# A change to a kernel

A Trainium2 kernel in raw Bass. Each change is traced through the code before it is run; then its result is given, and at the end why.

## The inputs

From the reference program:

~~~python
D_MODEL = 1024
BATCH = 1
SEQ = 256
DEPTH = 2
GRID_W = 64
CTX_LEN = 256
EPS = 1e-6
F32 = jnp.float32
MLA_HEADS = 4
MLA_Q_RANK = 256
MLA_KV_RANK = 128
MLA_NOPE = 64
MLA_ROPE = 32
MLA_V = 64
MLA_QK = MLA_NOPE + MLA_ROPE
Q_BLOCK = 128
ROPE_BASE = 10000.0
HG_HEADS = 4
HG_DK = 64
HG_DV = 64
ML_HEADS = 4
ML_DK = 64
ML_DV = 64
RT_HEADS = 4
RT_DK = 64
RT_DV = 64
CHUNK = 64
N_BRANCH = 4
BRANCH_W = 256
D_FF = 4 * D_MODEL
IN_SIZES = (
    MLA_Q_RANK, MLA_KV_RANK, MLA_ROPE,
    HG_HEADS * HG_DK, HG_HEADS * HG_DV, HG_HEADS * HG_DK, HG_HEADS * HG_DK, HG_HEADS * HG_DV,
    ML_HEADS * ML_DK, ML_HEADS * ML_DK, ML_HEADS * ML_DV, ML_HEADS * ML_DV, 4 * ML_HEADS,
    RT_HEADS * RT_DK, RT_HEADS * RT_DK, RT_HEADS * RT_DV, RT_HEADS * RT_DV,
    N_BRANCH * D_MODEL,
)
IN_WIDTH = sum(IN_SIZES)
kernel_name = 'hybrid_mla_hgrn2_mlstm_retention_dit'
~~~

The reference program's inputs, by name, type and shape:

~~~text
x: float32 [1, 256, 1024]
c: float32 [1, 1024]
ctx: float32 [1, 256, 1024]
c_ctx: float32 [1024]
w_mod: float32 [2, 1024, 6144]
b_mod: float32 [2, 6144]
norm1_g: float32 [2, 1024]
norm2_g: float32 [2, 1024]
w_in: float32 [2, 1024, 7856]
mla_qa_g: float32 [2, 256]
mla_kva_g: float32 [2, 128]
w_uq: float32 [2, 256, 384]
w_ukv: float32 [2, 128, 512]
mla_qn_g: float32 [2, 96]
mla_kn_g: float32 [2, 96]
hg_lb_raw: float32 [2, 256]
hg_norm_g: float32 [2, 64]
ml_gate_b: float32 [2, 16]
ml_norm_g: float32 [2, 64]
rt_decay_logit: float32 [2, 2, 4]
rt_norm_g: float32 [2, 64]
w_branch: float32 [2, 4, 256, 1024]
w_out: float32 [2, 1024, 1024]
w_ff1: float32 [2, 1024, 4096]
w_ff2: float32 [2, 4096, 1024]
~~~

## The kernel

This version passes the check below. Parts that the changes do not touch are left out, as marked.

~~~python
from contextlib import ExitStack
import concourse.bass as bass
from concourse import mybir
ALU = mybir.AluOpType
ACT = mybir.ActivationFunctionType
F32 = mybir.dt.float32
F32R = mybir.dt.float32r
BF16 = mybir.dt.bfloat16
U16 = mybir.dt.uint16
AX_X = mybir.AxisListType.X
P = 128
D = 1024
# ... lines 13 to 21 left out
ROTATING = 6
# ... lines 23 to 25 left out
IN_COLS = {
    "ql": (0, 256), "kv": (256, 416),
    "hq": (416, 672), "hv": (672, 928), "hff": (928, 1184), "hfb": (1184, 1440), "hg": (1440, 1696),
# ... lines 29 to 46 left out
    def at(self, event):
        return self.sem, self.reached.get(event, 1)
# ... lines 49 to 69 left out
FIRST = 4
FIRST_TILES = [(name, j) for name in ("hff", "hfb") for j in range(2)]
# ... lines 72 to 75 left out
PARTED = [("in", n) for n in ("hff", "hfb", "hv", "hg", "mq", "mk", "mv", "mo", "rq", "rk", "rv", "rg")]
# ... lines 77 to 102 left out
def weight_plan():
    plan = []
    for l in range(DEPTH):
        for n in ("hff", "hfb", "hq", "hv", "hg", "mq", "mk", "mv", "mo", "rq", "rk", "rv", "rg"):
# ... lines 107 to 131 left out
TB = {"mf": (0, 512), "mb": (512, 1024), "pair": (1024, 1024 + 6 * 128)}
NTB = 1792
NTR = 4 * 512 + 512
def build(nc, io, reached):
    with ExitStack() as ctx:
        def sb(name, cols, dt=F32):
            return ctx.enter_context(nc.sbuf_tensor(name, [P, cols], dt))
# ... lines 139 to 145 left out
        pair_mask = tb[:, TB["pair"][0]:TB["pair"][1]].bitcast(U16)
# ... lines 147 to 176 left out
        PS = [ctx.enter_context(nc.psum_tensor(f"ps{b}", [P, T], F32)) for b in range(ROTATING + 2)]
# ... lines 178 to 244 left out
        GP = sb("GP", 256)[:, :].rearrange("p (s g) -> p s g", s=4)
# ... lines 246 to 267 left out
        product = signal("product")
# ... lines 269 to 275 left out
        s_first = [signal(f"first_modulation_loaded{i}") for i in range(2 * FIRST)]
# ... lines 277 to 279 left out
        s_mod = signal("modulation")
# ... lines 281 to 361 left out
        def bank_of(name):
            return PS[banks.get(name, 0)]
# ... lines 364 to 374 left out
        def _(pe):
            turn = [0]
            holder = {}
            def bank(name, fixed=None):
                b = ROTATING + fixed if fixed is not None else turn[0] % ROTATING
# ... lines 380 to 386 left out
                return PS[b]
# ... lines 388 to 427 left out
                    ps = bank(key)
                    for k in range(KD):
                        value_step(l, name, j, k, ps)
                else:
                    parted(key, l, ("in", name), j, M_HI, M_LO,
                           nt if name in ("hq", "hg", "mq", "mo", "rq", "rg", "ql") else T,
                           m=32 if (name, j) == ("kv", 1) else P)
            def gate_products(l):
                new_last[("in", l, "mo")] = ("mgp", l)
                pe.wait_ge(*s_ml.at(("mg", l)))
                ps = bank(("mgp", l))
                for k in range(KD):
                    for x in (M_HI, M_LO):
                        last = pe.matmul(ps[0:32, :], MG_W[:, k, :], x[:, k, :], start=(k == 0 and x is M_HI),
                                         stop=(k == KD - 1 and x is M_LO))
                last.then_inc(*product.up(("mgp", l)))
            def gate_columns(l):
                pe.wait_ge(*s_pa.at(("mgc", l)))
                ps = bank(("mg", l, 0))
                for i in range(4):
                    last = pe.matmul(ps[:, i * 16:(i + 1) * 16], SG[0:32, 0, i * P:(i + 1) * P], tab("sel16", 32),
                                     start=True, stop=True)
                last.then_inc(*product.up(("mg", l, 0)))
            def modulate_rows(ps, w, i, first, last_one):
                for k in range(KD):
                    c = 32 * (k % 4)
                    last = pe.matmul(ps[c:c + 32, 0:256], conditions(k, i), w[:, k, :],
                                     start=(first and k < 4), stop=(last_one and k >= 4))
                return last
            def modulation(key):
                pack = pack_of(key)
                i = key[2] - pack[1]
                w = weights(pe, key)[:, 0:2048].rearrange("p (k c) -> p k c", k=KD)
                ps = bank(("mrow", pack), fixed=1) if i == 0 else PS[ROTATING + 1]
                modulate_rows(ps, w, i, i == 0, key == pack_end(pack)).then_inc(*product.up(key))
                new_last[key] = key
            def modulation_columns(pack):
                n = pack[2]
                pe.wait_ge(*s_row.at(("row", pack)))
                ps = bank(("mcol", pack))
                for j in range(2):
# ... lines 469 to 474 stand in the diff
                ps = bank(("mrow", i), fixed=-2 + i % 2)
                for x in range(2):
                    pe.wait_ge(s_first[2 * i + x].sem, 16)
                    last = modulate_rows(ps, first_block(2 * i + x), x, x == 0, x == 1)
                last.then_inc(*product.up(("mrow", i)))
            def first_columns(i):
                pe.wait_ge(*s_row.at(("row", i)))
                ps = bank(("mcol", i), fixed=1)
                for j in range(2):
                    a = 256 * (i % 2) + j * P
                    last = pe.matmul(ps[:, 4 * j:4 * j + 4], SQ[:, 0, a:a + P], tab("sel")[:, 0:4], start=True, stop=True)
                last.then_inc(*product.up(("mcol", i)))
            def first_products(l):
# ... lines 488 to 496 stand in the diff
                        if k % 4 == 0:
# ... lines 498 to 505 stand in the diff
                        last = pe.matmul(ps[:, :], w_hi, M_LO[:, k, :], start=False, stop=(k == KD - 1))
# ... lines 507 to 514 stand in the diff
                    ps = bank(("ss", l, w, 0), fixed=0)
                    for k in range(1, KD, 2):
                        pe.wait_ge(*s_sum.at(("sum", l, w, k)))
                        last = pe.matmul(ps[:, 0:n], tab("ones"), ACC[:, k - 1, 0:n], start=(k == 1), stop=(k == KD - 1))
                    last.then_inc(*product.up(("ss", l, w, 0)))
                    return
                sums = [(s, slice(s * LAT, (s + 1) * LAT), bank(("ss", l, w, s), fixed=None if s else 0))
                        for s in range(n // LAT)]
                pe.wait_ge(*s_sum.at(("sum", l, w, KD - 2)))
                for s, a, ps in sums:
                    pe.matmul(ps[:, 0:LAT], tab("ones"), ACC[:, 0, a], start=True, stop=False)
                for s, a, ps in sums:
                    pe.wait_ge(*s_sq.at(("sq", l, w, KD - 1, s)))
                    pe.matmul(ps[:, 0:LAT], tab("ones"), ACC[:, KD - 1, a], start=False, stop=True)\
                        .then_inc(*product.up(("ss", l, w, s)))
            def spread(key, columns, nt, m=P):
                ps = bank(key)
                for s in range(nt):
                    last = pe.matmul(ps[0:m, s * P:(s + 1) * P], columns[:, s:s + 1].broadcast_to([P, m]),
                                     tab("ident"), start=True, stop=True)
                last.then_inc(*product.up(key))
            def merge(l, n, ms=range(KD)):
                nt = T if l == 0 else LAT
                last_round = 1 if l == 0 else 0
                for m in ms:
                    j, i = divmod(m, 2)
                    slot = weights(pe, ("gate", l, n, j))
                    wb = slot[:, 2048:2560].rearrange("p (k c) -> p k c", k=2)
                    parted(("gt", l, n, m), l, ("gate", n, j), i, M_HI, M_LO, nt)
                    if m == 0:
                        pe.wait_ge(*s_og.at(("og", n, l, last_round if n == ML else 1)))
                    dense(("br", l, n, m), wb, i * P, OUT[:, n % 2], 2, nt)
                    if i:
                        new_last[("gate", l, n, j)] = ("br", l, n, m)
                    else:
                        for key in extra(l, "gate", (n, j)):
                            modulation(key)
            def branch_turn(n, l, g):
                pe.wait_ge(*s_ov.at(("on", n, l, g)))
                ps = bank(("ot", n, l, g))
                for j in range(2):
                    for i in range(2):
# ... lines 557 to 580 left out
            def hgrn_level(l, L):
# ... lines 582 to 585 left out
                for j in range(HEADS // group):
                    pair = [bank(("hl", l, L, d, j)) for d in range(2)]
                    for i in range(8):
                        h, c = divmod(group * nch * j + i, nch)
                        for x in range(2 if L < 64 else 1):
                            for d, ps in enumerate(pair):
# ... lines 592 to 602 left out
            def hgrn_cross(l):
# ... lines 604 to 606 left out
                for j in range(2):
                    pair = [bank(("h128", l, j, d)) for d in range(2)]
                    for i in range(2):
                        for g in range(nseg):
                            o = (i * nseg + g) * P
                            for d, ps in enumerate(pair):
# ... lines 613 to 676 left out
            def mlstm_turn(l):
                for r, src in enumerate((GP, FP)):
# ... lines 679 to 683 left out
            def mlstm_scores(l, h):
# ... lines 685 to 688 left out
                pair = [bank(("lqk", l, h, b)) for b in range(2)]
                for i in range(2):
                    s = slice(i * P, (i + 1) * P)
                    for ps, k, q in ((pair[0], LK[near, j, s], LQ[near, j, 0:LAT]), (pair[1], LK2[far, j, s], LQ2[far, j, :])):
                        last = pe.matmul(ps[:, i * 256:(i + 1) * 256], k, q, start=True, stop=True)
                        if i:
                            last.then_inc(*product.up(("lqk", l, h, 0 if ps is pair[0] else 1)))
# ... lines 696 to 742 left out
            def retention_scores(l, j):
                for b in range(3 if l == 0 else 2):
                    pair = [bank(("rqk", l, 2 * j + e, b)) for e in range(2)]
                    q0 = LAT if b == 2 else 0
                    for i in range(2):
                        s = i if b == 0 else 2 + i
                        for e, ps in enumerate(pair):
# ... lines 750 to 848 left out
            def mla_output(l, j, g, n):
                pe.wait_ge(*s_aa.at(("pt", l, 2 * j + 1, g, 1)))
                ps = bank(("o", MLA, l, j), fixed=j) if g == 0 else PS[ROTATING + j]
# ... lines 852 to 862 left out
                    ps = bank(("rb", l, j))
                    for t in range(4 if l == 0 else 2):
                        g, i = divmod(t, 2)
                        for e in range(2):
                            c = 4 * i + 2 * j + e
                            last = pe.matmul(ps[64 * e:64 * e + 64, t * P:(t + 1) * P],
                                             asum[:, g, c:c + 1].broadcast_to([P, HD]), tab("ident"), start=True, stop=True)
                    last.then_inc(*product.up(("rb", l, j)))
            def ff_multiply(l, f):
                nt = T if l == 0 else LAT
                kind, _, b, *half = ff_block(l, f)
                kt, width = (KD, 256) if kind == "ff1" else (16, P)
                w_hi, w_lo = [w.rearrange("p (k c) -> p k c", k=kt) for w in ff_parts(l, f)]
                x_hi, x_lo = (H_HI, H_LO) if kind == "ff1" else (HID_HI, HID_LO)
                for j in range(width // P):
                    key = ff_product(l, f, j)
                    ps = bank(key)
                    c = slice(j * P, (j + 1) * P)
                    for k in range(kt):
                        if j == 0 and k % (kt // 2) == 0:
                            pe.wait_ge(*s_wlo.at((l, f, k // (kt // 2))))
                        if f % (2 * KD) == KD:
                            pe.wait_ge(*s_f2.at(("hid", l, 16 * half[0] + k)))
                        pe.matmul(ps[:, 0:nt], w_hi[:, k, c], x_hi[:, k, 0:nt], start=(k == 0), stop=False)
                        pe.matmul(ps[:, 0:nt], w_hi[:, k, c], x_lo[:, k, 0:nt], start=False, stop=False)
                        last = pe.matmul(ps[:, 0:nt], w_lo[:, k, c], x_hi[:, k, 0:nt], start=False, stop=(k == kt - 1))
                    last.then_inc(*product.up(key))
            def ff_first(l):
                nt = T if l == 0 else LAT
                tiles = [(f, j, bank(ff_product(l, f, j))) for f in range(2) for j in range(2)]
                for k in range(KD):
                    pe.wait_ge(*s_h.at(("h", l, 1, k)))
                    for f, j, ps in tiles:
                        w_hi, w_lo = [w.rearrange("p (k c) -> p k c", k=KD)[:, k, j * P:(j + 1) * P] for w in ff_parts(l, f)]
                        if j == 0 and k % 4 == 0:
                            pe.wait_ge(*s_wlo.at((l, f, k // 4)))
                        pe.matmul(ps[:, 0:nt], w_hi, H_HI[:, k, 0:nt], start=(k == 0), stop=False)
                        pe.matmul(ps[:, 0:nt], w_lo, H_HI[:, k, 0:nt], start=False, stop=False)
                    pe.wait_ge(*s_hl.at(("hl", l, k)))
                    for f, j, ps in tiles:
                        w_hi = ff_parts(l, f)[0].rearrange("p (k c) -> p k c", k=KD)[:, k, j * P:(j + 1) * P]
# ... lines 904 to 909 stand in the diff
                rounds = range(2 if l == 0 else 1)
                norm_sum(l, 0)
                if l == 0:
                    first_rows(0)
                first_products(l)
                def fill(tiles):
                    for name, j in tiles:
                        proj(l, name, j)
                        if j == (1 if name in VALUES else 0):
                            for key in extra(l, "in", name):
                                modulation(key)
                fill([("hq", 0), ("hq", 1)])
                fill([("hv", j) for j in range(4)])
                hgrn_self(l)
                fill(FILL[0])
                for L in LEVELS:
                    hgrn_level(l, L)
                    fill(FILL[L])
                hgrn_cross(l)
                fill(FILL[128])
                gate_products(l)
                fill([("rq", 0), ("rq", 1)])
                gate_columns(l)
                fill([("rk", 0), ("rk", 1)])
                mlstm_rows(l)
                hgrn_values(l)
                if l == 0:
                    modulation_columns(PACKS[0])
                mlstm_turn(l)
                for j in range(2):
                    proj(l, "rg", j)
                    if j == 0:
                        for i in range(2):
                            branch_sum(HG, l, i)
                merge(l, HG, [0, 1])
                mlstm(l)
                for j in range(2):
                    proj(l, "kv", j)
                for j in range(2):
                    proj(l, "ql", j)
                for g in rounds:
# ... lines 951 to 961 left out
                for n, (h, g) in enumerate(work):
                    if n + 1 < len(work):
                        mla_scores(l, *work[n + 1])
                    mla_values(l, h, g, n)
                    merge(l, RT, rt_fill(l, n))
                    if n + 1 == len(work):
                        mla_spread(l)
                    if h % 2:
                        mla_output(l, h // 2, g, n)
                merge(l, MLA)
                for b in range(4):
                    for j in range(2):
                        parted(("wo", l, 2 * b + j), l, ("out", b), j, A_HI, A_LO, nt,
                               "a" if b + j == 0 else None)
                        if l == 0 and b + j == 0:
                            modulation_columns(PACKS[2])
                    new_last[("out", l, b)] = ("wo", l, 2 * b + 1)
                norm_sum(l, 1)
                ff_first(l)
                for f in range(1, FF_STEPS):
                    if f > 1:
                        ff_multiply(l, f)
        @block.sync
        def _(sp):
            def load(n):
                key = plan[n]
                if n >= SLOTS and blocks_last:
                    last = blocks_last[plan[n - SLOTS]]
                    before = plan[n - SLOTS]
                    user = s_wlo if before[0] in ("ff1", "ff2") and last[0] in range(DEPTH) else product
                    if before[0] == "mod" and before[1:] in DOTS:
                        user = s_dot
                    sp.wait_ge(*user.at(last))
                base = (n % SLOTS) * SLOT
                for a, b, src in sources(key):
                    sp.dma_start(ring[:, base + a:base + b], src).then_inc(loaded[n % SLOTS].sem, 16)
            sp.dma_start(csv, io["c"]).then_inc(s_cond.sem, 16)
            for i in range(2):
                sp.dma_start(X[:, 4 * i:4 * i + 4], io["x"][:, 4 * i:4 * i + 4]).then_inc(s_input[i].sem, 16)
            def load_first(i):
                for x in range(2):
# ... lines 1003 to 1013 stand in the diff
                _, _, src = sources(plan[i])[0]
                sp.dma_start(ring[:, i * SLOT + 1024:i * SLOT + 2048], src[:, 1024:2048]).then_inc(loaded[i].sem, 16)
            load_first(3)
            load(2)
            sp.dma_start(tb[:, :], io["tables16"]).then_inc(s_masks.sem, 16)
            for n in range(3, len(plan)):
                load(n)
                if plan[n][0] == "gate" and plan[n][2:] == (HG, 1):
                    l = plan[n][1]
                    sp.wait_ge(*product.at(("o", HG, l, 1)))
                    sp.wait_ge(*s_hd.at(("early", l, 256)))
                    sp.dma_start(RTAB, io["tables_rt"]).then_inc(s_rtab.sem, 16)
                if plan[n] == ff_block(0, 2):
                    sp.wait_ge(*product.at(("wo", 0, KD - 1)))
                    sp.dma_start(crow, io["c_rows"]).then_inc(s_crow.sem, 16)
                if plan[n] == ("in", 1, "hq"):
                    for i, ks in enumerate((slice(0, 6), slice(6, KD))):
                        sp.wait_ge(*s_x.at(("x", 0, 1, ks.stop - 1)))
                        sp.dma_start(io["spill"][:, ks], X[:, ks, 0:LAT]).then_inc(s_spill[i].sem, 16)
                if plan[n][0] == "gate" and plan[n][2:] == (RT, 2):
                    l = plan[n][1]
                    sp.wait_ge(*s_og.at(("og", RT, l, 1)))
                    if l:
                        for i in range(2):
                            sp.wait_ge(s_spill[i].sem, 16)
                    sp.dma_start(XR[:, :, 0:LAT] if l else XR, io["spill"] if l else io["x"]).then_inc(s_xr.sem, 16)
                if plan[n][0] == "up":
                    sp.wait_ge(*s_og.at(("og", HG, plan[n][1], 1)))
                    sp.dma_start(unit(27)[0:QK], io["tables_mla"]).then_inc(s_atab.sem, 16)
            sp.wait_ge(*s_x.at(("x", DEPTH - 1, 1, KD - 1)))
            sp.dma_start(io["out"], X[:, :, 0:LAT]).then_inc(s_out.sem, 16)
            sp.wait_ge(s_out.sem, 16)
        @block.scalar
        def _(act):
            def square(l, w, k):
                n = T if (w == 0 or l == 0) else LAT
                if l == 0 and w == 0 and k % 4 == 0:
                    act.wait_ge(s_input[k // 4].sem, 16)
                if l > 0 or w > 0:
                    x = (l if w else l - 1, 0 if w else 1, k)
                    if k == KD - 1:
                        for s in range(n // LAT):
                            a = slice(s * LAT, (s + 1) * LAT)
                            act.wait_ge(*s_x.at(("x", *x) if (s + 1) * LAT == n else ("first", *x)))
                            act.activation(ACC[:, k, a], X[:, k, a], ACT.Square, scale=D ** -0.5)\
                                .then_inc(*s_sq.up(("sq", l, w, k, s)))
                        return
                    act.wait_ge(*s_x.at(("x", *x)))
                act.activation(ACC[:, k, 0:n], X[:, k, 0:n], ACT.Square, scale=D ** -0.5)\
                    .then_inc(*s_sq.up(("sq", l, w, k)))
            def norm(l, w):
                n = T if (w == 0 or l == 0) else LAT
                if w or l:
                    act.preload_act_table_set("natural_log_exp_and_others")
                if w == 0 and l:
                    part_high(l, ("in", "hff"))
                    part_high(l, ("in", "hfb"))
                for k in range(KD) if w or l == 0 else [KD - 1]:
                    if w == 1 and k in (0, 2, 4):
                        part_high(l, ("out", 1 + k // 2))
                    square(l, w, k)
                    if w == 1 and k in (4, 6):
                        split_high(l, k // 2 - 2)
                if l == 0 and w == 0:
                    act.preload_act_table_set("natural_log_exp_and_others")
                    act.wait_ge(s_tab.sem, 16)
                for s in range(1 if l == 0 and w == 0 else n // LAT):
                    ps = read(act, ("ss", l, w, s))
                    freed(("ss", l, w, s), "squares", ("ln", l, w, s))
                    a = slice(0, n) if l == 0 and w == 0 else slice(s * LAT, (s + 1) * LAT)
                    r = RS[:, 0, a]
                    act.activation(r, ps[:, 0:a.stop - a.start], ACT.Ln, bias=tab("eps")).then_inc(*s_sq.up(("ln", l, w, s)))
                    act.wait_ge(*s_sq.at(("ln", l, w, s)))
# ... lines 1087 to 1094 stand in the diff
                        if k == 0 and s + 1 < n // LAT:
                            act.wait_ge(*s_nrm.at(("first", l, w)))
                        else:
                            act.wait_ge(*s_nrm.at(("n", l, w, k)))
                        a = slice(s * LAT, (s + 1) * LAT)
                        last = act.activation(high[:, k, a], raw[:, k, a], ACT.Identity, bias=shift[:, k, s:s + 1])
# ... lines 1101 to 1110 stand in the diff
                    act.wait_ge(sem.sem, 16)
                    c = slice(1024 * x, 1024 * (x + 1))
                    act.activation(high_of(("in", name))[:, c], ring[:, i * SLOT:i * SLOT + 2048][:, c], ACT.Copy)\
                        .then_inc(*s_mh.up(("w", 0, ("in", name), x)))
            def first_rows(i):
                ps = read(act, ("mrow", i))
                freed(("mrow", i), "modulation_rows", ("row", i))
                if i >= 2:
                    act.wait_ge(*product.at(("mcol", i - 2)))
                act.activation(SQ[:, 0, 256 * (i % 2):256 * (i % 2) + 256], ps[:, 0:256], ACT.Copy)\
                    .then_inc(*s_row.up(("row", i)))
            def condition_rows():
                act.wait_ge(s_crow.sem, 16)
                act.activation(crow, crow, ACT.Silu).then_inc(*s_sil.up("rows"))
            def modulation_rows(pack):
                act.wait_ge(*product.at(pack_end(pack)))
                if PACKS.index(pack):
                    act.wait_ge(*product.at(("mcol", PACKS[PACKS.index(pack) - 1])))
                freed(("mrow", pack), "modulation_rows", ("row", pack))
                act.activation(mrow, PS[ROTATING + 1][:, 0:256], ACT.Copy).then_inc(*s_row.up(("row", pack)))
            def part_high(l, part):
                before = before_part(l, part) if part in PARTED else None
                if before:
                    act.wait_ge(*product.at(before))
                if (l, part) == (1, PARTED[1]):
                    act.wait_ge(*s_dot.at(("mod",) + DOTS[-1]))
                raw = weights(act, part_key(l, part))
                hi = high_of(part)
                a, b = IN_COLS[part[1]] if part[0] == "in" else (0, 256)
                h = KD * (b - a) // 2
                for x in range(2):
                    act.activation(hi[:, h * x:h * (x + 1)], raw[:, h * x:h * (x + 1)], ACT.Copy)\
                        .then_inc(*s_mh.up(("w", l, part, x)))
            def hgrn_halves(l):
                act.wait_ge(*s_hp.at(("pt", l, 32, 1, 1 - l)))
                for j in range(2 if l == 0 else 1):
                    for d, (rows, t) in enumerate(((FW, BW), (BW, FW))):
                        ps = read(act, ("hl", l, 64, d, j))
                        freed(("hl", l, 64, d, j), "hgrn_cross", ("x64", l, d, j))
                        o = PT[l][rows].rearrange("p h c t -> p (h c) t")[:, 8 * j:8 * j + 8, t]
                        act.activation(o, ps[rows, :].rearrange("p (x t) -> p x t", x=8), ACT.Copy)\
                            .then_inc(*s_hx.up(("x64", l, d, j)))
# ... lines 1153 to 1185 left out
            def evac(l, name, j):
                nt = T if l == 0 else LAT
                key = (name, l, j)
                if name in ("hff", "hfb"):
                    ps = read(act, key)
                    keys, r = (EARLY, FW) if name == "hff" else (LATE, BW)
# ... lines 1192 to 1411 left out
            act.wait_ge(*s_mod.at("zero"))
            act.activation(wide[:, :, 14:16], csv, ACT.Silu).then_inc(*s_sil.up("wide"))
            for l in range(DEPTH):
                nt = T if l == 0 else LAT
                norm(l, 0)
                if l == 0:
                    act.wait_ge(*s_mod.at("lbdiff"))
                    act.activation(lbt[:, 4:8], lbt[:, 0:4], ACT.Sigmoid).then_inc(*s_sil.up("lb"))
                part_high(l, ("in", "hq"))
                for name in ("hff", "hfb", "hq"):
                    for j in range(2):
                        evac(l, name, j)
                    if name == "hfb":
                        act.preload_act_table(ACT.Silu)
                    if name == "hff":
# ... lines 1427 to 1466 left out
                mla_head_norms(l)
                merge(l, ML, ML_FILL)
                branch_features(RT, l)
                work = work_of(l)
                mla_exp(l, *work[0], 0)
                for n, (h, g) in enumerate(work):
                    if n + 1 < len(work):
                        mla_exp(l, *work[n + 1], n + 1)
                    mla_turned(l, h, g, n)
                    merge(l, RT, rt_fill(l, n))
                for j in range(2):
                    ps = read(act, ("rb", l, j))
                    freed(("rb", l, j), "branch_raw", ("rb", l, j))
                    act.activation(RS[:, j, 0:nt], ps[:, 0:nt], ACT.Copy).then_inc(*s_oa.up(("rb", l, j)))
                merge(l, MLA)
                if l == 0:
                    modulation_rows(PACKS[2])
                merged_high(l, [KD - 2, KD - 1])
                norm(l, 1)
                split_high(l, 2)
                for f in range(FF_STEPS):
                    first = ff_block(l, f)[0] == "ff1"
                    if first:
                        hidden(l, 2 * ff_block(l, f)[2])
                    m = f - 3 * KD
                    if m > 0 and l + 1 < DEPTH:
                        square(l + 1, 0, m - 1)
                    if 0 < f and f + 2 < FF_STEPS:
                        split_high(l, f + 2)
                    if first:
                        hidden(l, 2 * ff_block(l, f)[2] + 1)
                    if l == 0 and f == 0:
                        condition_rows()
        @block.vector
        def _(dve):
            def norm(l, w):
                n = T if (w == 0 or l == 0) else LAT
                if l == 0 and w == 0:
                    for k in range(1, KD, 2):
                        dve.wait_ge(*s_sq.at(("sq", l, w, k)))
                        dve.tensor_tensor(ACC[:, k - 1, :], ACC[:, k - 1, :], ACC[:, k, :], ALU.add)\
# ... lines 1508 to 1513 stand in the diff
                    dve.wait_ge(*s_sq.at(("rt", l, w, 0)))
                raw = NR if w else ACC
# ... lines 1516 to 1521 stand in the diff
                        if k == 0 and (l or w):
                            dve.wait_ge(*s_sq.at(("rt", l, w, s)))
                        if k == 0 and s:
                            last.then_inc(*s_nrm.up(("first", l, w)))
# ... lines 1526 to 1534 stand in the diff
            def input_low(l, w, k):
                n = T if (w == 0 or l == 0) else LAT
                raw, high, low = (NR, H_HI, H_LO) if w else (ACC, M_HI, M_LO)
                dve.wait_ge(*s_h.at(("h", l, w, k)))
                if l and not w:
                    dve.wait_ge(s_spill[k // 6].sem, 16)
                for s in range(n // LAT):
                    a = slice(s * LAT, (s + 1) * LAT)
                    last = dve.scalar_tensor_tensor(out=low[:, k, a], in0=raw[:, k, a],
                                                    scalar=modv[:, l, 24 * w + k, s:s + 1], in1=high[:, k, a],
                                                    op0=ALU.add, op1=ALU.subtract)
                last.then_inc(*s_hl.up((("ml", "hl")[w], l, k)))
            def sum_square(l, w, k):
                n = T if (w == 0 or l == 0) else LAT
                dve.wait_ge(*s_sq.at(("sq", l, w, k)))
                if k > 1:
                    dve.wait_ge(*s_sum.at(("sum", l, w, k - 1)))
                dve.tensor_tensor(ACC[:, 0, 0:n], ACC[:, 0, 0:n], ACC[:, k, 0:n], ALU.add)\
                    .then_inc(*s_sum.up(("sum", l, w, k)))
            def part_low(l, part, halves=range(2)):
                i = place[part_key(l, part)]
                raw = ring[:, (i % SLOTS) * SLOT:(i % SLOTS + 1) * SLOT]
                hi, lo = high_of(part), low_of(l, part)
                a, b = IN_COLS[part[1]] if part[0] == "in" else (0, 256)
                h = KD * (b - a) // 2
                for x in halves:
                    c = slice(h * x, h * (x + 1))
                    dve.wait_ge(*s_mh.at(("w", l, part, x)))
                    dve.tensor_tensor(lo[:, c], raw[:, c], hi[:, c], ALU.subtract).then_inc(*s_ml.up(("w", l, part, x)))
            def gate_low(l):
                a = (place[("in", l, "mo")] % SLOTS) * SLOT + 2048
                raw = ring[:, a:a + KD * 16].rearrange("p (k c) -> p k c", k=KD)
                dve.wait_ge(*s_mh.at(("mg", l)))
                dve.tensor_tensor(MG_W[:, :, 16:32], raw, MG_W[:, :, 0:16], ALU.subtract).then_inc(*s_ml.up(("mg", l)))
            def merged_low(l, ks):
                nt = T if l == 0 else LAT
                for k in ks:
                    dve.wait_ge(*s_mh.at(("a", l, k)))
                    dve.scalar_tensor_tensor(out=A_LO[:, k, 0:nt], in0=ACC[:, k, 0:nt], scalar=0.5, in1=A_HI[:, k, 0:nt],
                                             op0=ALU.mult, op1=ALU.subtract)\
                        .then_inc(*s_ml.up(("a", l, k)))
            def split_low(l, f):
# ... lines 1577 to 1590 left out
            def first_modulation(i):
                ps = read(dve, ("mcol", i))
                freed(("mcol", i), "modulation", ("first", i))
                m = modv[:, 0, 0:16, :].rearrange("p (x q j) s -> p q j x s", x=2, q=FIRST)[:, i]
                b = prm(0, "bmod")[:, 0:16].rearrange("p (x q j) -> p q j x", x=2, q=FIRST)[:, i]
                dve.tensor_tensor(m, ps[:, 0:8].rearrange("p (j x s) -> p j x s", j=2, x=2),
                                  b.unsqueeze(3).broadcast_to([P, 2, 2, 2]), ALU.add).then_inc(*s_mod.up(("first", i)))
                dve.wait_ge(*s_mod.at(("first", i)))
                k = slice(2 * i, 2 * i + 2)
                dve.scalar_tensor_tensor(out=coefv[:, 0, 0, k], in0=modv[:, 0, 8 + 2 * i:10 + 2 * i, :], scalar=1.0,
                                         in1=prm(0, "g1")[:, k].unsqueeze(2).broadcast_to([P, 2, 2]),
                                         op0=ALU.add, op1=ALU.mult).then_inc(*s_mod.up(("coef", 0, 0, i)))
                dve.wait_ge(*s_mod.at(("coef", 0, 0, i)))
# ... lines 1604 to 1624 left out
            def dot_sums(l, b, n):
# ... lines 1626 to 1628 left out
                dve.tensor_tensor(modv[:, l, m, 0:sides], modv[:, l, m, 0:sides],
                                  prm(l, "bmod")[:, m].unsqueeze(2).broadcast_to([P, 2 * n, sides]), ALU.add)\
                    .then_inc(*s_mod.up(("sum", l, b)))
                dve.wait_ge(*s_mod.at(("sum", l, b)))
                for w, scale in ((0, 4), (1, 16)):
                    if l and b <= scale < b + n:
                        dve.scalar_tensor_tensor(out=coefv[:, l, w, :, 0:sides],
                                                 in0=modv[:, l, 24 * w + 8:24 * w + 16, 0:sides], scalar=1.0,
                                                 in1=prm(l, ("g1", "g2")[w]).unsqueeze(2).broadcast_to([P, KD, sides]),
                                                 op0=ALU.add, op1=ALU.mult).then_inc(*s_mod.up(("coef", l, w)))
                        dve.wait_ge(*s_mod.at(("coef", l, w)))
            def modulation(pack):
# ... lines 1641 to 1644 left out
                dve.tensor_tensor(modv[:, l, m, :].rearrange("p (x j) s -> p j x s", j=2),
                                  ps[:, 0:4 * n].rearrange("p (j x s) -> p j x s", j=2, x=n),
                                  prm(l, "bmod")[:, m].rearrange("p (x j) -> p j x", j=2).unsqueeze(3).broadcast_to([P, 2, n, 2]),
                                  ALU.add).then_inc(*s_mod.up(pack))
                for w, scale in ((0, 4), (1, 16)):
                    if (l or w) and b <= scale < b + n:
                        dve.wait_ge(*s_mod.at(pack))
                        if pack[1] + n < scale + 4:
                            continue
                        dve.scalar_tensor_tensor(out=coefv[:, l, w], in0=modv[:, l, 24 * w + 8:24 * w + 16, :], scalar=1.0,
                                                 in1=prm(l, ("g1", "g2")[w]).unsqueeze(2).broadcast_to([P, KD, 2]),
                                                 op0=ALU.add, op1=ALU.mult).then_inc(*s_mod.up(("coef", l, w)))
                        dve.wait_ge(*s_mod.at(("coef", l, w)))
# ... lines 1658 to 1681 left out
            def hgrn_gates(l, name, keys, r):
# ... lines 1683 to 1688 left out
                last.then_inc(*s_hd.up((("kf", "kf0")[name == "hff"], l)))
# ... lines 1690 to 1754 left out
            def branch_features(n, l):
# ... lines 1756 to 1764 left out
                if n == HG:
                    part_low(l, ("gate", n, 0))
# ... lines 1767 to 1771 left out
            def branch_tokens(l):
# ... lines 1773 to 1787 left out
                part_low(l, ("gate", ML, 0))
# ... lines 1789 to 1797 left out
            def merge(l, n, ms=range(KD)):
                nt = T if l == 0 else LAT
                for m in ms:
                    if m % 2 == 0:
                        part_low(l, next_part(("gate", n, m // 2)))
# ... lines 1803 to 1832 left out
            def mlstm_columns(l):
# ... lines 1834 to 1838 left out
                gp = GP.rearrange("p s (d x) -> p s d x", d=2)[:, :, :, 0:HEADS]
# ... lines 1840 to 1861 left out
            def mlstm(l):
                nt = T if l == 0 else LAT
                nb = 6 if l == 0 else 4
                for h in range(HEADS):
                    for d in range(2):
# ... lines 1867 to 1870 left out
                        for b in range(nb):
                            s, q0 = (b, 0) if b < 4 else (b - 2, LAT)
                            last = dve.tensor_scalar(LE[d][:, b, :], ps[:, q0:q0 + LAT],
                                                     GP[:, s, 32 * d + h:32 * d + h + 1], 0.0, ALU.subtract, ALU.max)
# ... lines 1875 to 1911 left out
            def lower_bounds():
                dve.tensor_tensor(lbt[:, 0:4], prm(1, "lb"), prm(0, "lb"), ALU.subtract).then_inc(*s_mod.up("lbdiff"))
# ... lines 1914 to 2037 left out
            dve.memset(GP, 0.0)
# ... lines 2039 to 2041 left out
            dve.memset(zero4, 0.0).then_inc(*s_mod.up("zero"))
            dve.wait_ge(*s_mod.at("zero"))
            for l in range(DEPTH):
# ... lines 2045 to 2048 left out
                part_low(l, ("in", "hq"))
                if l:
                    hgrn_gates(l, "hff", EARLY, FW)
                part_low(l, ("in", "hv"))
                if l == 0:
                    dve.wait_ge(*s_sil.at("lb"))
                    dve.tensor_scalar(lbt[:, 8:12], zero4, -1.0, 1.0, ALU.mult, ALU.add)
                    dve.tensor_scalar(lbt[:, 12:16], lbt[:, 4:8], -1.0, 1.0, ALU.mult, ALU.add).then_inc(*s_mod.up("oml"))
                    dve.wait_ge(*s_mod.at("oml"))
                if l:
                    hgrn_gates(l, "hfb", LATE, BW)
                part_low(l, ("in", "hg"))
# ... lines 2061 to 2064 left out
                part_low(l, ("in", "mq"))
                for L in LEVELS:
# ... lines 2067 to 2074 left out
                    for name in {1: ("mk",), 4: ("mv",), 16: ("mo",)}.get(L, ()):
                        part_low(l, ("in", name))
# ... lines 2077 to 2080 left out
                part_low(l, ("in", "rq"))
                part_low(l, ("in", "rk"))
# ... lines 2083 to 2085 left out
                part_low(l, ("in", "rv"))
# ... lines 2087 to 2091 left out
                part_low(l, ("in", "rg"))
# ... lines 2093 to 2100 left out
                part_low(l, ("in", "ql"))
# ... lines 2102 to 2116 left out
                for j in range(2):
# ... lines 2118 to 2120 left out
                    dve.tensor_tensor(OUT[:, MLA % 2, j, 0:nt], PS[ROTATING + j][:, 0:nt], RS[:, j, 0:nt], ALU.mult)\
# ... lines 2122 to 2124 left out
                for m in range(KD):
                    if m in (0, 2, 4):
                        part_low(l, ("out", 1 + m // 2))
# ... lines 2128 to 2142 left out
                for f in range(FF_STEPS):
# ... lines 2144 to 2152 left out
                    else:
                        if f == FF_STEPS - 1 and l + 1 < DEPTH:
                            part_low(l + 1, ("in", "hff"))
                            part_low(l + 1, ("in", "hfb"))
# ... lines 2157 to 2224 left out
def tables():
# ... lines 2226 to 2229 left out
    tf = np.zeros((P, NTF), f)
# ... lines 2231 to 2243 left out
    rotm, rotr = np.zeros((P, P), f), np.zeros((P, P), f)
# ... lines 2245 to 2252 left out
    tm = np.zeros((QK, 2 * LAT), f)
# ... lines 2254 to 2265 left out
    tb = np.zeros((P, NTB), f)
    tb[:, 0:512] = (t[None, None] >= s).reshape(P, 512)
    tb[:, 512:1024] = (t[None, None] <= s).reshape(P, 512)
    for i, L in enumerate(LEVELS[:-1]):
        tb[:, TB["pair"][0] + i * P:TB["pair"][0] + (i + 1) * P] = \
            (p[:, None] // (2 * L) == p[None] // (2 * L)) & (p[:, None] // L != p[None] // L)
    return tf, tb, tm, tr
def kernel(x, c, ctx, c_ctx, w_mod, b_mod, norm1_g, norm2_g, w_in, mla_qa_g, mla_kva_g, w_uq, w_ukv,
# ... lines 2274 to 2289 left out
    params = np.zeros((P, DEPTH * NPAR), np.float32)
# ... lines 2291 to 2348 left out
~~~

## The check

Each version is built for the chip and then run in the instruction-level simulator with its race detector on. The run must end, and the outputs must be finite and agree with the reference within bounds. A version can fail by a data race, a semaphore race, a deadlock, NaN or inf, wrong values, a read of memory that it has not written, or a refusal by the build. The simulator fills memory that was never written with NaN and refuses most reads of bytes that still belong to an earlier tile.

## Change 1, to the kernel above

~~~diff
--- before.py
+++ after.py
@@ -469,6 +469,10 @@
                     last = pe.matmul(ps[:, j * 2 * n:(j + 1) * 2 * n], mrow[:, j * P:(j + 1) * P], tab("sel")[:, 0:2 * n],
                                      start=True, stop=True)
                 last.then_inc(*product.up(("mcol", pack)))
+            def warm(n):
+                zeros = GP.rearrange("p s g -> p (s g)")
+                for i in range(n):
+                    pe.matmul(PS[ROTATING - 1][:, 0:256], zeros[:, 0:P], zeros, start=True, stop=True)
             def first_rows(i):
                 if i == 0:
                     pe.wait_ge(*s_sil.at("wide"))
@@ -488,9 +492,9 @@
                 tiles = [(bank((name, l, j)), name, j) for name, j in FIRST_TILES]
                 if l == 0:
                     first_columns(0)
+                    warm(4)
                 for k in range(KD):
-                    if l == 0 and k == 2:
-                        first_rows(2)
+                    pair = k // 2 + 1 if l == 0 and k % 2 == 0 and k // 2 + 1 < FIRST else None
                     pe.wait_ge(*s_h.at(("h", l, 0, k)))
                     for ps, name, j in tiles:
                         w_hi, w_lo = [w[:, k, j * P:(j + 1) * P] for w in split(l, ("in", name))]
@@ -498,8 +502,8 @@
                             pe.wait_ge(*s_ml.at(("w", l, ("in", name), k // 4)))
                         pe.matmul(ps[:, :], w_hi, M_HI[:, k, :], start=(k == 0), stop=False)
                         pe.matmul(ps[:, :], w_lo, M_HI[:, k, :], start=False, stop=False)
-                    if l == 0 and k in (1, 2, 4):
-                        first_columns(k // 2 + 1)
+                    if pair:
+                        first_rows(pair)
                     pe.wait_ge(*s_hl.at(("ml", l, k)))
                     for ps, name, j in tiles:
                         w_hi = split(l, ("in", name))[0][:, k, j * P:(j + 1) * P]
@@ -507,8 +511,8 @@
                         if k == KD - 1:
                             last.then_inc(*product.up((name, l, j)))
                             new_last[("in", l, name)] = (name, l, j)
-                    if l == 0 and k in (0, 3):
-                        first_rows(1 if k == 0 else 3)
+                    if pair:
+                        first_columns(pair)
             def norm_sum(l, w):
                 n = T if (w == 0 or l == 0) else LAT
                 if l == 0 and w == 0:
@@ -904,6 +908,8 @@
                         last = pe.matmul(ps[:, 0:nt], w_hi, H_LO[:, k, 0:nt], start=False, stop=(k == KD - 1))
                         if k == KD - 1:
                             last.then_inc(*product.up(ff_product(l, f, j)))
+            pe.wait_ge(*s_mod.at("zero"))
+            warm(12)
             pe.wait_ge(s_tab.sem, 16)
             for l in range(DEPTH):
                 nt = T if l == 0 else LAT
@@ -1003,11 +1009,11 @@
                     a = (i + FIRST * x) * 2048
                     sp.dma_start(unit(4 * (2 * i + x), 4), io["w_mod"][:, a:a + 2048]).then_inc(s_first[2 * i + x].sem, 16)
             sp.dma_start(tf[:, :], io["tables"]).then_inc(s_tab.sem, 16)
-            load_first(0)
             sp.dma_start(par[:, :], io["params"]).then_inc(s_par.sem, 16)
             for i in range(2):
                 _, _, src = sources(plan[i])[0]
                 sp.dma_start(ring[:, i * SLOT:i * SLOT + 1024], src[:, 0:1024]).then_inc(s_half[i].sem, 16)
+            load_first(0)
             load_first(1)
             load_first(2)
             for i in range(2):
@@ -1087,8 +1093,8 @@
                     act.activation(r, r, ACT.Exp, scale=-0.5).then_inc(*s_sq.up(("rt", l, w, s)))
                 shift = modv[:, l, 24 * w:24 * w + KD, :]
                 if l == 0 and w == 0:
+                    first_high(0)
                     first_rows(0)
-                    first_high(0)
                 high, raw = (H_HI, NR) if w else (M_HI, ACC)
                 for k in range(KD):
                     for s in range(n // LAT):
@@ -1101,10 +1107,10 @@
                     last.then_inc(*s_h.up(("h", l, w, k)))
                     if w == 0 and k == KD - 1:
                         act.preload_act_table(ACT.Sigmoid)
+                    if l == 0 and w == 0 and k == 3:
+                        first_high(1)
                     if l == 0 and w == 0 and k in (1, 3, 5):
                         first_rows(k // 2 + 1)
-                    if l == 0 and w == 0 and k == 3:
-                        first_high(1)
             def first_high(x):
                 for i, name in enumerate(("hff", "hfb")):
                     sem = (loaded if x else s_half)[i]
@@ -1508,6 +1514,8 @@
                             .then_inc(*s_sum.up(("sum", l, w, k)))
                     for i in range(2):
                         dve.wait_ge(s_input[i].sem, 16)
+                    part_low(l, ("in", "hff"), [0])
+                    part_low(l, ("in", "hfb"), [0])
                     dve.wait_ge(s_par.sem, 16)
                     first_modulation(0)
                 if l == 0 and w == 0:
@@ -1516,6 +1524,9 @@
                 for k in range(KD):
                     if l == 0 and w == 0 and k and k % 2 == 0:
                         input_low(l, w, k - 1)
+                        if k == 4:
+                            part_low(l, ("in", "hff"), [1])
+                            part_low(l, ("in", "hfb"), [1])
                         first_modulation(k // 2)
                     for s in range(n // LAT):
                         a = slice(s * LAT, (s + 1) * LAT)
@@ -1526,9 +1537,6 @@
                         last = dve.scalar_tensor_tensor(out=raw[:, k, a], in0=X[:, k, a], scalar=coefv[:, l, w, k, s:s + 1],
                                                         in1=RS[:, 0, a], op0=ALU.mult, op1=ALU.mult)
                     last.then_inc(*s_nrm.up(("n", l, w, k)))
-                    if l == 0 and w == 0 and k in (1, 3):
-                        part_low(l, ("in", "hff"), [k // 2])
-                        part_low(l, ("in", "hfb"), [k // 2])
                     if k % 2 or (k and (l or w)):
                         input_low(l, w, k - 1)
                 input_low(l, w, KD - 1)
~~~

### Trace

1. Hunks in order.
- PE gains `warm(n)`: n fp32 matmuls from `GP` into `PS[ROTATING - 1]` = PS[5], columns 0:256, with no increment.
- `first_products` calls `warm(4)` after `first_columns(0)`. It also sets `pair`, which runs `first_rows(pair)` between the high and low products and `first_columns(pair)` after the low ones.
- The PE prologue waits `s_mod.at("zero")`, then runs `warm(12)`.
- SP moves `load_first(0)` behind the `par` load and the two half loads.
- ACT runs `first_high(0)` before `first_rows(0)`, and `first_high(1)` before `first_rows(2)`.
- DVE runs `part_low(..., [0])` before the `s_par` wait and `part_low(..., [1])` at k == 4; the calls at k in (1, 3) go.

2. Operands of `warm`. `GP` is `sb("GP", 256)` seen as `p s g` with s = 4, g = 64. Merging back to `p (s g)` gives 256 contiguous fp32 columns. The stationary is [128,128], the moving [128,256], and the output [128,256] fp32 is 1 KiB inside one 2 KiB bank. Both operands are SBUF and the destination is PSUM, so this is legal for TensorE. `GP` is in the enclosing scope of `build`, and PE's `mlstm_turn` already names it.

3. Are the bytes of `GP` written before PE reads them? DVE issues `dve.memset(GP, 0.0)`, later `dve.memset(zero4, 0.0).then_inc(*s_mod.up("zero"))`. PE has `pe.wait_ge(*s_mod.at("zero"))` directly before `warm(12)`. The Trainium skill calls the VectorE queue strict FIFO, and the increment fires on completion of the later memset, so the zeros have landed. All 256 columns are covered: no NaN. `s_mod` increments printed are all on DVE, so this wait can only be met in that engine's order.
Could a later writer of `GP` overtake `warm`? `GP` carries gate columns, whose product `("mg", l, 0)` PE issues far later. The writing lines are left out, but any writer that needs those columns follows a later PE product, and matmuls complete in program order.

4. Bank 5 users. `first_rows(i)` asks `fixed=-2 + i % 2`, so b = 4 for i = 0, 2 and b = 5 for i = 1, 3. The four tiles of `first_products` rotate. `norm_sum` uses `fixed=0` = bank 6; `first_columns` uses `fixed=1` = bank 7. `first_rows(0)` has a fixed bank; whether that advances `turn` is in left-out lines, but the rotating calls before the tiles are none (norm_sum at l = 0 takes fixed 0 and returns), so the tiles take 0 to 3.
`warm(12)` precedes every reader. `warm(4)` comes after `first_rows(0)` (bank 4) and before `first_rows(1)` (bank 5). No engine has bank 5 to read at that moment: ACT's `read(act, ("mrow", 1))` waits for a product PE issues after `warm(4)`. The bits left set by `warm` are cleared by `start=(first and k < 4)`, one start in each of the four quadrants c = 0, 32, 64, 96. No collision, no stale sum.

5. PE order at k = 0: pair = 0 // 2 + 1 = 1. PE waits h0, then `s_ml.at(("w", 0, ("in", name), 0))`, does the high products, `first_rows(1)`, waits ml 0, low products, `first_columns(1)`, which waits `row 1`.
Can ACT reach row 1? ACT: identity k = 0, k = 1, then `first_rows(1)`. It needs n0 and n1 from DVE. DVE: n0, n1, `input_low(0)` (waits h0), then at k = 2 `input_low(1)` (waits h1), then `first_modulation(1)`, waiting mcol 1. n1 precedes every wait on mcol 1, and the mrow 1 product needs only h0, the half-0 low parts and two DMAs. The chain h0 → mrow 1 → row 1 → mcol 1 → first 1 runs without a cycle.

6. Middle trip, k = 2: pair = 2. `first_rows(2)` takes bank 4, freed by ACT's row 0. PE then waits ml 2 and row 2. DVE after first 1: n2, n3, `input_low(2)` gives ml 2. At k = 4: `input_low(3)`, then `part_low` half 1, which waits `s_mh` from `first_high(1)`, then `first_modulation(2)`.
Does moving `first_high(1)` tie a knot? ACT after k = 3 runs `first_high(1)`, needing only the `loaded` DMAs, then `first_rows(2)`, needing mrow 2 and mcol 0. Neither needs the half-1 low parts. Thus row 2 appears, PE issues mcol 2, and DVE goes on.

7. Last pair trip, k = 4: pair = 3 < FIRST = 4. PE waits h4, then, since k % 4 == 0, half 1 of `s_ml`. DVE issued that half before n4, so h4 already implies its issue. `first_rows(3)` takes bank 5, freed by row 1. Row 3 follows ACT's k = 5, needing n5; DVE issues n4, n5 and `input_low(4)` before `first_modulation(3)`. k = 6 gives pair 4, so None. Each of rows 1, 2, 3 and columns 1, 2, 3 is issued once, on trips 0, 2, 4.

8. `SQ` and bank 7 reuse. ACT writes `SQ` at 256*(i % 2) and for i >= 2 waits `mcol i - 2`. mcol 0 and mcol 1 come earlier on PE than mrow 2 and mrow 3. Bank 7 for mcol i follows `freed(("mcol", i - 1), "modulation", ...)` on DVE, a read finished before the n-values that PE's trip needed. Closed.

9. The early start: does `part_low` half 0 before `first_modulation(0)` block anyone? It waits `first_high(0)`, which ACT issues after Ln and Exp. Those need the `ss` product, hence `s_sum`, which DVE raised in its loop above. `first_high(0)` waits `s_half`; the new SP order loads those without a wait. `first_rows(0)` follows on ACT, needing mrow 0, which PE issues after `norm_sum`. mcol 0 then releases DVE. No cycle.
Each half of each part is still split exactly once; `s_mh` and `s_ml` each keep their one printed incrementing engine here. Raw bytes are covered transitively through ACT's wait.

10. Destination bytes. `high_of` and `low_of` for hff and hfb are left out. Half 0 is now written without the former order behind mrow 0, and the high half 1 without that behind mrow 2. If those buffers shared space with `unit(...)` holding first blocks, that would race. The printed lines do not show such sharing; half 0 was already written while blocks 2 to 7 were unread, so only units 0 to 7 matter for it. For high half 1 the question is blocks 4 and 5. It stays open, not shown.

11. SP move: each first block has its own semaphore `s_first[2 * i + x]` and its own unit; PE waits 16 on each. Order among DMAs carries no claim. Instruction legality on ACT is unchanged: Copy sits in every table set per the Trainium skill.

12. Weighing: no printed line gives a cycle, collision or unwritten read. The riskiest new access is `warm` reading `GP` and writing PS[5]; it is closed by `pe.wait_ge(*s_mod.at("zero"))` and by the PE order before `first_rows(1)`. The remaining doubt is the layout in step 10, whose failure would be a data race. The forecast is a pass.

Verdict before the run: it passes the check (chance of passing: 83 in 100).

### Result

The version passed the check. It also gave the right result on a Trainium2 chip.

## Why change 1 passed

A near version failed with a data race:

~~~text
PsumBankConflict: PSUM bank conflict (core 0): DVE READ(ps7) and the earlier PE WRITE(ps7) both use PSUM bank 7, partitions 0-31, and nothing orders them: the earlier instruction is PE instruction #38 and engine DVE is only synchronized with PE instructions through #34.
Prior Instruction I-99 :  PE Matmult out=[dt.float32@ps7_set:[[512, 128], [1, 256]]] in=[dt.float32@GP_set:[[256, 128], [1, 256]], dt.float32@GP_set:[[256, 128], [1, 128]]] start_tensor_calc=True stop_tensor_calc=True tile_size=(128, 128) tile_position=(0, 0) 
[cut]
~~~

From that version to this one:

~~~diff
--- before.py
+++ after.py
@@ -473,5 +473,5 @@
                 zeros = GP.rearrange("p s g -> p (s g)")
                 for i in range(n):
-                    pe.matmul(PS[ROTATING + 1][:, 0:256], zeros[:, 0:P], zeros, start=True, stop=True)
+                    pe.matmul(PS[ROTATING - 1][:, 0:256], zeros[:, 0:P], zeros, start=True, stop=True)
             def first_rows(i):
                 if i == 0:
~~~

The delicate place is `warm(4)`, which sits directly behind `first_columns(0)` and carries no increment. `first_columns(0)` writes `bank(("mcol", i), fixed=1)`, bank 6 + 1 = 7, and DVE reads that bank in `first_modulation(0)` as soon as the product is up.

The line that keeps it right is `pe.matmul(PS[ROTATING - 1][:, 0:256], ...)`, which puts the filler in bank 5. Between `warm(12)` and `first_rows(1)` no printed line reads bank 5. `first_rows(1)` comes later on PE, its four `start` matmuls overwrite there, and ACT reads only after that product.

The near version wrote `PS[ROTATING + 1]`, bank 7. The PE count fits the message: 12 from `warm(12)`, 4 from `norm_sum`, 16 from `first_rows(0)` and 2 from `first_columns(0)` make 34; `warm(4)` ends at 38. DVE is ordered through #34 and the clash is with #38. The reader is likely the `tensor_tensor` of `first_modulation(0)`; the message names only `DVE READ(ps7)`.

The deciding rule comes from the message, and the Trainium skill's PSUM page agrees: two engines on one bank and quadrant need an order. In the near version `warm(4)` also covers the columns 0:8 that DVE needs, so an unlucky order would also read zeros (not run).

The trace in hindsight. The forecast was right. Step 4 decided it: it put `first_columns` on bank 7 and found no reader of bank 5 at the time of `warm(4)`, which is exactly what separates the two versions.

Step 4 left the advance of `turn` to left-out lines; the pass fits its tiles at 0 to 3. Step 3 inferred from queue order that the `GP` zeros had landed, which the simulator run bears out for this version. The chip's right result does not test it, since no printed line reads what `warm` writes before it is overwritten. Step 10 left open, behind the unprinted `high_of`, `low_of` and `unit`, whether high half 1 could overwrite blocks 4 and 5; the race detector found no such overlap unordered. The step did not say that low half 1, which waits only for `first_high(1)`, lost the same order behind mrow 2; the pass covers it too. Steps 5 to 7 and 9 ruled out a cycle, and the run ended.

To carry over. When filler matmuls without an increment are added to PE, list which engine may still be reading the target bank at each call, above all right after a product that another engine has just been released to read.
